# A change to a kernel

A Trainium2 kernel in Tile. Each change is traced through the code before it is run; then its result is given, and at the end why.

## The inputs

From the reference program:

~~~python
D_MODEL = 1024
BATCH = 1
SEQ = 512
DEPTH = 2
N_MIXERS = 3
N_SSD_LAYERS = (DEPTH + 2) // N_MIXERS
N_S5_LAYERS = (DEPTH + 1) // N_MIXERS
N_DSA_LAYERS = DEPTH // N_MIXERS
NORM_EPS = 1e-6
FFN_DIM = 2816
SSD_INNER = 2 * D_MODEL
SSD_HEAD_DIM = 64
SSD_HEADS = SSD_INNER // SSD_HEAD_DIM
SSD_GROUPS = 8
SSD_HEADS_PER_GROUP = SSD_HEADS // SSD_GROUPS
SSD_STATE = 128
SSD_CONV = 4
SSD_CONV_DIM = SSD_INNER + 2 * SSD_GROUPS * SSD_STATE
SSD_PROJ = SSD_INNER + SSD_CONV_DIM + SSD_HEADS
SCAN_CHUNK_MAX = 256
S5_GROUP_WIDTH = 16
S5_GROUPS = D_MODEL // S5_GROUP_WIDTH
S5_STATE = 64
ATTN_HEADS = 16
ATTN_HEAD_DIM = D_MODEL // ATTN_HEADS
IDX_HEADS = 8
IDX_DIM = 64
TOPK_MAX = 256
QUERY_BLOCK = 128
ROPE_THETA = 10000.0
DSA_Q = ATTN_HEADS * ATTN_HEAD_DIM
DSA_PROJ = DSA_SPLITS[-1] + IDX_HEADS
kernel_name = "hybrid_ssd_s5_dsa_macaron"
~~~

The reference program's inputs, by name, type and shape:

~~~text
x: float32 [1, 512, 1024]
ffn1_norm: float32 [2, 1024]
ffn1_w_in: float32 [2, 1024, 5632]
ffn1_w_out: float32 [2, 2816, 1024]
mix_norm: float32 [2, 1024]
ffn2_norm: float32 [2, 1024]
ffn2_w_in: float32 [2, 1024, 5632]
ffn2_w_out: float32 [2, 2816, 1024]
ssd_in_proj: float32 [1, 1024, 6176]
ssd_conv_w: float32 [1, 4, 4096]
ssd_conv_b: float32 [1, 4096]
ssd_dt_bias: float32 [1, 32]
ssd_a_log: float32 [1, 32]
ssd_d: float32 [1, 32]
ssd_gate_norm: float32 [1, 2048]
ssd_out_proj: float32 [1, 2048, 1024]
s5_b_re: float32 [1, 64, 64, 16]
s5_b_im: float32 [1, 64, 64, 16]
s5_c_re: float32 [1, 64, 16, 64]
s5_c_im: float32 [1, 64, 16, 64]
s5_lam_re: float32 [1, 64, 64]
s5_lam_im: float32 [1, 64, 64]
s5_log_step: float32 [1, 64]
s5_d: float32 [1, 1024]
s5_glu_w: float32 [1, 1024, 2048]
s5_glu_b: float32 [1, 2048]
dsa_in_proj: float32 [0, 1024, 1736]
dsa_out_proj: float32 [0, 1024, 1024]
final_norm: float32 [1024]
~~~

## The kernel

This version passes the check below. Parts that the changes do not touch are left out, as marked.

~~~python
import math
from contextlib import ExitStack
import concourse.bass as bass
import concourse.tile as tile
from concourse import mybir
from concourse.masks import make_identity
from concourse._compat import with_exitstack
F32 = mybir.dt.float32
F32R = mybir.dt.float32r
I32 = mybir.dt.int32
AF = mybir.ActivationFunctionType
OP = mybir.AluOpType
AX = mybir.AxisListType
T = 512
D = 1024
KD = 8
FF = 2816
FT = 22
FH = 11
NG = 8
EPS = 1e-6
MAGIC = 12582912.0
MAN = {mybir.EngineType.PE}
STAGES = ["f1_0", "ssd", "f2_0", "f1_1", "s5", "f2_1"]
@with_exitstack
def trunk_kernel(ctx, tc, x, ffn1_norm, ffn1_w_in, ffn1_w_out, mix_norm, ffn2_norm, ffn2_w_in, ffn2_w_out,
# ... lines 27 to 30 left out
    V, S, G, PE = nc.vector, nc.scalar, nc.gpsimd, nc.tensor
    const = ctx.enter_context(tc.tile_pool(name="const", bufs=1))
    wpool = ctx.enter_context(tc.tile_pool(name="wpool", bufs=3))
    hpool = ctx.enter_context(tc.tile_pool(name="hpool", bufs=8))
    work = ctx.enter_context(tc.tile_pool(name="work", bufs=2))
    psum = ctx.enter_context(tc.tile_pool(name="psum", bufs=4, space=bass.MemoryType.PSUM))
    dram = ctx.enter_context(tc.tile_pool(name="dram", bufs=1, space=bass.MemoryType.DRAM))
    def mm_ps():
        return psum.tile([128, 512], F32, tag="mm", name="mm", bufs=4)
    def aux_ps():
        return psum.tile([128, 512], F32, tag="aux", name="aux", bufs=4)
    def rows_ap(src, r0, n, w=128):
        return bass.AP(tensor=src.tensor, offset=src.offset + r0 * w, ap=[[w, n], [1, w]])
    ident = const.tile([128, 128], F32, name="ident")
    G.memset(ident, 0.0)
    make_identity(nc, ident)
    identr = const.tile([128, 128], F32R, name="identr")
    V.tensor_copy(identr, ident)
    ones = const.tile([128, 128], F32, name="ones")
    V.memset(ones, 1.0)
    kmask = const.tile([128, 16], F32, name="kmask")
    V.tensor_reduce(kmask, ident.rearrange("p (k q) -> p k q", q=8), axis=AX.X, op=OP.add)
    qres = const.tile([128, 8], F32, name="qres")
    V.tensor_reduce(qres, ident.rearrange("p (k q) -> p q k", q=8), axis=AX.X, op=OP.add)
    qsel = const.tile([128, 128], F32, name="qsel")
    V.tensor_copy(qsel.rearrange("p (c q) -> p c q", q=8), qres[:, None, :].to_broadcast([128, 16, 8]))
    perm = const.tile([128, 128], F32, name="perm")
    V.tensor_copy(perm.rearrange("p (c q) -> p c q", q=8), ident.rearrange("p (q c) -> p c q", q=8))
    xT = [const.tile([128, T], F32, name=f"xT{d}") for d in range(KD)]
    xin_es = ExitStack()
    xin = xin_es.enter_context(tc.tile_pool(name="xin", bufs=1))
    xt4 = xin.tile([128, 4, D], F32, name="xt4")
# ... lines 63 to 65 left out
    vrow = [xin.tile([n, 128], F32, name=f"vrow{i}") for i, n in enumerate((104, 128, 18, 16))]
    cols = [const.tile([128, v.shape[0]], F32, name=f"cols{i}") for i, v in enumerate(vrow)]
    C = {"f1": (3, 0), "cw": (1, 0), "sd": (2, 0), "dtb": (2, 16), "al": (2, 17)}
    def cols_of(i):
        n = vrow[i].shape[0]
        p = aux_ps()
        PE.transpose(p[:, :n], vrow[i], ident[0:n, 0:n])
        V.tensor_copy(cols[i], p[:, :n])
# ... lines 74 to 82 left out
    sdr = xin.tile([16, 2], F32, name="sdr")
# ... lines 84 to 88 left out
    def col(nm, j=0, n=1):
        i, r0 = C[nm]
        return cols[i][:, r0 + j:r0 + j + n]
    def newton_rsqrt(ps4, n, scale):
        v = work.tile([128, 16], F32, name="nw_v")[:, :n]
        hv = work.tile([128, 16], F32, name="nw_h")[:, :n]
        y = work.tile([128, 16], F32, name="nw_y")[:, :n]
        a = work.tile([128, 16], F32, name="nw_a")[:, :n]
        V.tensor_scalar(v, ps4, scale, EPS, op0=OP.mult, op1=OP.add)
        V.tensor_scalar(hv, v, -0.5, None, op0=OP.mult)
        V.tensor_scalar(a.bitcast(I32), v.bitcast(I32), 1, None, op0=OP.logical_shift_right)
        V.tensor_scalar(y.bitcast(I32), a.bitcast(I32), -1, 0x5f3759df, op0=OP.mult, op1=OP.add)
        for _ in range(3):
# ... lines 102 to 104 left out
        return y
    def compact_sum(accs, p=None, first=True, last=True):
        p = p or aux_ps()
        for i, acc in enumerate(accs):
            for c in range(4):
                for q in range(4):
                    PE.matmul(p[q * 32:(q + 1) * 32, c:c + 1], acc[:, c * 128 + q * 32:c * 128 + q * 32 + 32],
                              ones[:, 0:1], start=first and i == 0 and c == 0, stop=last and i == len(accs) - 1,
                              skip_group_check=True)
        return p
    def bcast_rows(y4):
        p = aux_ps()
        for c in range(4):
            PE.transpose(p[:, c * 128:(c + 1) * 128], y4[:, c:c + 1].to_broadcast([128, 128]), ident)
        return p
    class Prep:
        def __init__(self, kind, gain, sink=None):
            self.kind, self.gain, self.sink = kind, gain, sink
            self.H, self.L = [None] * KD, [None] * KD
            self.acc = None
        def square(self, d):
            sq = work.tile([128, T], F32, name="sq")
            S.activation(sq, xT[d], AF.Square)
            if d == 0:
                self.acc = work.tile([128, T], F32, name="acc", bufs=1)
                V.tensor_copy(self.acc, sq)
            elif d < KD - 1:
                V.tensor_tensor(self.acc, self.acc, sq, op=OP.add)
            else:
                self.ps = compact_sum([self.acc, sq])
        def take(self, d):
            g = col(self.gain[0], self.gain[1] + d)
            if self.kind == "hilo":
                h = hpool.tile([128, T], F32R, name="hH")
                S.activation(h, xT[d], AF.Copy, scale=g)
                lo = hpool.tile([128, T], F32R, name="hL")
                V.scalar_tensor_tensor(lo, xT[d], g, h.bitcast(F32), op0=OP.mult, op1=OP.subtract)
                self.H[d], self.L[d] = h, lo
                self.square(d)
            else:
                self.square(d)
                self.sink(d, g)
        def finish(self):
            self.y4 = newton_rsqrt(self.ps[:, 0:4], 4, 1.0 / D)
            if self.kind == "hilo":
                self.rbc = work.tile([128, T], F32, name="rbc")
                S.copy(self.rbc, bcast_rows(self.y4))
    def load_w(src, kt, eng=None):
        st = wpool.tile([128, KD, 128], F32, name="wst", bufs=4)[:, :kt]
        (eng or nc.sync).dma_start(st, src.rearrange("(k p) c -> p k c", p=128))
        return split_w(st, kt)
    def split_w(st, kt):
        hi = wpool.tile([128, KD, 128], F32R, name="whi", bufs=3)[:, :kt]
        S.copy(hi, st)
        lo = wpool.tile([128, KD, 128], F32R, name="wlo", bufs=3)[:, :kt]
        V.tensor_tensor(lo, st, hi.bitcast(F32), op=OP.subtract)
        return hi, lo
    def proj(ps, w, H, L, first=True, last=True):
        hi, lo = w
        n = len(H)
        for k in range(n):
            PE.matmul(ps, hi[:, k], H[k], start=first and k == 0, stop=False)
            PE.matmul(ps, hi[:, k], L[k], start=False, stop=False)
            PE.matmul(ps, lo[:, k], H[k], start=False, stop=last and k == n - 1)
    def ffn(pr, w_in, w_out, nxt, fill=()):
        fill = list(fill)
        def pop():
            if fill:
                fill.pop(0)()
        with tc.tile_pool(name="ffn", bufs=2) as fp:
            for half in range(2):
                AH, AL = [], []
                for f in range(half * FH, half * FH + FH):
                    pg, pu = mm_ps(), mm_ps()
                    wg = load_w(w_in[:, f * 128:(f + 1) * 128], KD)
                    proj(pg, wg, pr.H, pr.L)
                    wu = load_w(w_in[:, FF + f * 128:FF + (f + 1) * 128], KD)
                    proj(pu, wu, pr.H, pr.L)
                    gt = fp.tile([128, T], F32, name="gt")
                    V.tensor_tensor(gt, pg, pr.rbc, op=OP.mult)
                    sg = fp.tile([128, T], F32, name="sg")
                    S.activation(sg, gt, AF.Silu)
                    up = fp.tile([128, T], F32, name="up")
                    V.tensor_tensor(up, pu, pr.rbc, op=OP.mult)
                    V.tensor_tensor(up, up, sg, op=OP.mult)
                    ah = fp.tile([128, T], F32R, name="ah", bufs=FH)
                    S.copy(ah, up)
                    al = fp.tile([128, T], F32R, name="al", bufs=FH)
                    V.tensor_tensor(al, up, ah.bitcast(F32), op=OP.subtract)
                    AH.append(ah)
                    AL.append(al)
                    pop()
                f0 = half * FH * 128
                for d in range(KD):
                    po = mm_ps()
                    for a, b in ((0, 6), (6, FH)):
                        w = load_w(w_out[f0 + a * 128:f0 + b * 128, d * 128:(d + 1) * 128], b - a)
                        proj(po, w, AH[a:b], AL[a:b], first=a == 0, last=b == FH)
                    V.scalar_tensor_tensor(xT[d], po, 0.5, xT[d], op0=OP.mult, op1=OP.add)
                    if half == 1:
                        nxt.take(d)
                    pop()
            while fill:
                fill.pop(0)()
        nxt.finish()
    def ssd(pr, nxt):
        w_in, w_out = ssd_in_proj[0], ssd_out_proj[0]
        with ExitStack() as es:
            sc = es.enter_context(tc.tile_pool(name="ssdc", bufs=1))
            sp = es.enter_context(tc.tile_pool(name="ssd", bufs=2))
            wd = wpool.tile([128, KD, 128], F32, name="wst", bufs=4)
# ... lines 216 to 220 left out
            v = sp.tile([128, T], F32, name="y")
            V.tensor_tensor(v, pd, pr.rbc, op=OP.mult)
            V.tensor_scalar(v, v, col("dtb"), None, op0=OP.add)
            ax = sp.tile([128, T], F32, name="m")
            V.scalar_tensor_tensor(ax, v, -1.0, v, op0=OP.mult, op1=OP.max)
            ex = sp.tile([128, T], F32, name="m")
            S.activation(ex, ax, AF.Exp, scale=-1.0)
            w1 = sp.tile([128, T], F32, name="cv")
            V.tensor_scalar(w1, ex, 1.0, None, op0=OP.add)
            ln = sp.tile([128, T], F32, name="y")
            S.activation(ln, w1, AF.Ln)
            rw = sp.tile([128, T], F32, name="m")
# ... lines 233 to 235 left out
            dt = sp.tile([128, T], F32, name="m")
            V.scalar_tensor_tensor(dt, v, 0.0, ln, op0=OP.max, op1=OP.add)
            V.tensor_tensor(dt, dt, w1, op=OP.subtract)
            acol = sc.tile([128, 1], F32, name="acol")
            S.activation(acol, col("al"), AF.Exp)
            V.tensor_scalar(acol, acol, -1.0, None, op0=OP.mult)
            dA = sp.tile([128, T], F32, name="y")
            V.tensor_scalar(dA, dt, acol, None, op0=OP.mult)
            rst = sp.tile([128, 4, 128], F32, tag="cb", name="rst", bufs=1)
            V.memset(rst, 1.0)
            V.memset(rst[:, :, 0:1], 0.0)
            cs = sp.tile([128, T], F32, name="y")
            V.tensor_tensor_scan(cs, rst.rearrange("p a b -> p (a b)"), dA, 0.0, op0=OP.mult, op1=OP.add)
            cse = sc.tile([128, 4], F32, name="cse")
            V.tensor_copy(cse, cs[:, 127::128])
            ew = sp.tile([128, T], F32, name="cv")
# ... lines 252 to 254 left out
            dce = sc.tile([128, 4], F32, name="dce")
            S.activation(dce, cse, AF.Exp)
            pack = sp.tile([128, T], F32, name="m")
# ... lines 258 to 260 left out
            tok = sc.tile([128, 4, 128], F32, name="tok")
            cshl = sc.tile([128, T], F32R, name="cshl")
            S.copy(cshl, cs)
            V.tensor_tensor(cshl[32:64], cs[32:64], cshl[32:64].bitcast(F32), op=OP.subtract)
            sel = sc.tile([128, 32], F32R, name="sel")
# ... lines 266 to 268 left out
            mneg = sc.tile([128, 128], F32R, name="mneg")
            mf = sp.tile([128, 128], F32, name="mf", bufs=1)
# ... lines 271 to 274 left out
            dd = sp.tile([32, 4, 32], F32, name="dd", bufs=1)
            V.tensor_tensor(dd, ident[0:32, None, 0:32].to_broadcast([32, 4, 32]),
                            dce[0:32, :, None].to_broadcast([32, 4, 32]), op=OP.mult)
            decS = sc.tile([128, 4, 32], F32, name="decS")
            def dt_tok():
                ptk = aux_ps()
                for c in range(4):
                    PE.transpose(ptk[:, c * 128:(c + 1) * 128], pack[:, c * 128:(c + 1) * 128], ident)
                V.tensor_copy(tok.rearrange("p a b -> p (a b)"), ptk)
                pds = aux_ps()
                PE.matmul(pds[:, :128], ones[0:32], dd.rearrange("p a b -> p (a b)"), start=True, stop=True)
                V.tensor_copy(decS.rearrange("p a b -> p (a b)"), pds[:, :128])
            def conv(ct):
# ... lines 288 to 290 left out
                raw = sp.tile([128, T + 4], F32, name="raw")
                G.memset(raw[:, 0:4], 0.0)
                V.tensor_tensor(raw[:, 4:], p, pr.rbc, op=OP.mult)
                cv = sp.tile([128, T], F32, name="cv")
# ... lines 295 to 299 left out
            def silu(cv, ct, nm):
                o = sp.tile([128, T], F32, name=nm)
                S.activation(o, cv, AF.Silu, bias=col("cb", ct))
                return o
            YH, YL = [None] * 16, [None] * 16
            pend = []
            def pop():
                if pend:
                    pend.pop(0)()
            def out_rows(a, b, last=False):
                for d in range(KD):
                    po = mm_ps()
                    proj(po, load_w(w_out[a * 128:b * 128, d * 128:(d + 1) * 128], b - a), YH[a:b], YL[a:b])
                    V.tensor_tensor(xT[d], po, xT[d], op=OP.add)
                    if last:
                        nxt.take(d)
                    pop()
            def gate(ct, nm):
                p = mm_ps()
                proj(p, load_w(w_in[:, ct * 128:(ct + 1) * 128], KD), pr.H, pr.L)
                z = sp.tile([128, T], F32, name="cv")
                V.tensor_tensor(z, p, pr.rbc, op=OP.mult)
                sz = sp.tile([128, T], F32, name=nm)
                S.activation(sz, z, AF.Silu)
                return sz
            def scan(g, BT, CT, XS, SZ):
                st = {}
                def head():
# ... lines 328 to 331 left out
                    st["cb"] = sp.tile([128, T], F32, name="cb", bufs=1)
                    S.copy(st["cb"], pcb)
                    dtx = sp.tile([128, 4, 256], F32, name="dtx", bufs=1)
                    wx = sp.tile([128, 3, 256], F32, name="wx", bufs=1)
# ... lines 336 to 351 left out
                    btok = sp.tile([128, 384], F32, name="btok", bufs=1)
                    S.copy(btok, pbt[:, :384])
                    st["dtx"], st["wx"], st["bt"] = dtx, wx, btok
                def states():
                    SS = [None] * 4
# ... lines 357 to 360 left out
                    for c in range(3):
                        sn = sp.tile([128, 256], F32, name=f"st{c + 1}", bufs=1)
# ... lines 363 to 372 left out
                def decay(e):
                    M = []
                    for hh in range(2):
# ... lines 376 to 379 left out
                        m = sp.tile([128, T], F32, name="m")
# ... lines 381 to 386 left out
                def outp(e):
                    M = st["M", e]
                    selp = sp.tile([128, 2, 64], F32R, name="selp")
# ... lines 390 to 393 left out
                    ecs = sp.tile([128, T], F32, name="ecs")
# ... lines 395 to 407 left out
                    y = sp.tile([128, T], F32, name="y")
# ... lines 409 to 411 left out
                    sq = work.tile([128, T], F32, name="sq")
                    S.activation(sq, y, AF.Square)
                    st["y", e], st["sq", e] = y, sq
                def norm():
                    st["r"] = newton_rsqrt(compact_sum([st["sq", 0], st["sq", 1]])[:, 0:4], 4, 1.0 / 256)
                def final():
                    pb = bcast_rows(st["r"])
                    for e in range(2):
                        yn = st["y", e]
                        V.scalar_tensor_tensor(yn, yn, col("gn", 2 * g + e), pb, op0=OP.mult, op1=OP.mult)
                        yh = sp.tile([128, T], F32R, name="yh", bufs=8)
                        S.copy(yh, yn)
                        yl = sp.tile([128, T], F32R, name="yl", bufs=8)
                        V.tensor_tensor(yl, yn, yh.bitcast(F32), op=OP.subtract)
                        YH[2 * g + e], YL[2 * g + e] = yh, yl
                def both(*fs):
                    return lambda: [f() for f in fs]
# ... lines 429 to 432 left out
            for g in range(NG):
                BT = silu(conv(16 + g), 16 + g, "BT")
                pop()
                CT = silu(conv(24 + g), 24 + g, "CT")
                pop()
                XS, SZ = [], []
# ... lines 439 to 461 left out
    s5 = {}
    def s5_setup(pp, part):
        if part == 0:
            s5["H"] = dram.tile([128, 64, 128], F32, name="d_H")
            s5["P"] = dram.tile([128, 64, 256], F32, name="d_P")
            s5["t"] = [dram.tile([128, 2, 8, 64], F32, name=f"d_t{i}") for i in range(8)]
        d_H, d_P, d_t = s5["H"], s5["P"], s5["t"]
        st = {}
        def sm(nm, n=64):
            return pp.tile([128, n], F32, name="p_" + nm, bufs=1)
        def tt(o, a, b, op):
            V.tensor_tensor(o, a, b, op=op)
# ... lines 474 to 490 left out
        def load():
            st["step"] = sm("step")
            G.dma_start(st["step"], bass.AP(tensor=s5_log_step.tensor, offset=s5_log_step.offset, ap=[[0, 128], [1, 64]]))
            lrow = pp.tile([64, 2, 2, 64], F32, name="p_lrow", bufs=1)
# ... lines 495 to 503 left out
            sg = pp.tile([128, 2], F32, name="p_sg", bufs=1)
# ... lines 505 to 508 left out
        def load_bc(i):
            gs = slice(i * 8, i * 8 + 8)
            for nm, top, bot in (("B1", s5_b_re, s5_b_im), ("B2", s5_b_im, s5_b_re)):
                st[nm, i] = pp.tile([128, 8, 16], F32, name="p_" + nm, bufs=2)
# ... lines 513 to 515 left out
            crow = pp.tile([128, 3, 64], F32, name="p_crow", bufs=2)
# ... lines 517 to 521 left out
            st["C", i] = pp.tile([128, 2, 8, 16], F32, name="p_C", bufs=2)
            S.copy(st["C", i].rearrange("p a g c -> p (a g c)"), p[:, 0:256])
        def load_d():
            drow = pp.tile([64, 16], F32, name="p_drow", bufs=1)
# ... lines 526 to 528 left out
            dT = pp.tile([16, 64], F32, name="p_dT", bufs=1)
            V.tensor_copy(dT, p[0:16, 0:64])
            st["dT"] = dT
            zz = pp.tile([16, 112], F32, name="p_zz", bufs=1)
# ... lines 533 to 536 left out
        def lam():
# ... lines 538 to 565 left out
            PR = pp.tile([128, 9, 64], F32, name="p_PR", bufs=1)
            PI = pp.tile([128, 9, 64], F32, name="p_PI", bufs=1)
# ... lines 568 to 571 left out
            tA = pp.tile([128, 8, 64], F32, name="p_tA", bufs=1)
            def cmul(oR, oI, aR, aI, bR, bI, t_):
                tt(oR, aR, bR, OP.mult)
                tt(t_, aI, bI, OP.mult)
                tt(oR, oR, t_, OP.subtract)
                tt(oI, aR, bI, OP.mult)
                tt(t_, aI, bR, OP.mult)
                tt(oI, oI, t_, OP.add)
# ... lines 580 to 601 left out
            ER = pp.tile([128, 8, 64], F32, tag="p_w", name="p_ER", bufs=5)
            EI = pp.tile([128, 8, 64], F32, tag="p_w", name="p_EI", bufs=5)
            cmul(ER, EI, PR[:, 0:8], PI[:, 0:8], c0r[:, None, :].to_broadcast([128, 8, 64]),
                 c0i[:, None, :].to_broadcast([128, 8, 64]), tA)
            for nm, e in (("ER", ER), ("EI", EI)):
                st[nm] = pp.tile([128, 64, 8], F32, name="p_r" + nm, bufs=1)
# ... lines 608 to 612 left out
            s5["rho"] = const.tile([128, 64], F32, name="rho")
            V.tensor_copy(s5["rho"], ea)
            V.tensor_scalar(s, s, st["sg"][:, 0:1], None, op0=OP.mult)
            def usq(cc, ss):
                tt(t, cc, ss, OP.mult)
                tt(cc, cc, cc, OP.mult)
                tt(d1, ss, ss, OP.mult)
                tt(den, cc, d1, OP.add)
                tt(cc, cc, d1, OP.subtract)
                V.tensor_scalar(den, den, -1.0, 2.0, op0=OP.mult, op1=OP.add)
                tt(cc, cc, den, OP.mult)
                V.scalar_tensor_tensor(ss, t, 2.0, den, op0=OP.mult, op1=OP.mult)
            for _ in range(3):
                usq(c, s)
            UC = pp.tile([128, 6, 64], F32, name="p_UC", bufs=1)
            US = pp.tile([128, 2, 6, 64], F32, name="p_US", bufs=1)
# ... lines 629 to 635 left out
            V.tensor_scalar(PR.rearrange("p a b -> p (a b)"), PR.rearrange("p a b -> p (a b)"), st["sg"][:, 0:1], None, op0=OP.mult)
# ... lines 637 to 639 left out
        def tables(i):
            gs = slice(i * 8, i * 8 + 8)
            cs = pp.tile([128, 2, 8, 64], F32, name="p_cs", bufs=2)
            tb = pp.tile([128, 2, 8, 32], F32, name="p_tb", bufs=1)
# ... lines 644 to 657 left out
        def ops(i):
            gs = slice(i * 4, i * 4 + 4)
            Ht = pp.tile([128, 4, 16, 8], F32, tag="p_w", name="p_Ht", bufs=5)
            t2 = pp.tile([128, 4, 9, 16], F32, tag="p_w", name="p_t2", bufs=5)
            def bm(a, m):
                return a[:, :, gs].rearrange("p m g -> p g m")[:, :, :, None].to_broadcast([128, 4, m, 16])
            def bc(a, m):
                return a[:, :, None, :].to_broadcast([128, 4, m, 16])
            def be(a):
                return a[:, gs][:, :, None, :].to_broadcast([128, 4, 16, 8])
            def bb(a):
                return a[:, :, :, None].to_broadcast([128, 4, 16, 8])
# ... lines 670 to 678 left out
            G9 = pp.tile([128, 4, 9, 16], F32, tag="p_w", name="p_G9", bufs=5)
# ... lines 680 to 683 left out
        def ops_pe(i):
# ... lines 685 to 691 left out
            hs = pp.tile([128, 4, 128], F32, tag="p_w", name="p_hs", bufs=5)
# ... lines 693 to 698 left out
            if i % 2 == 0:
                st["ks"] = pp.tile([16, 8, 128], F32, name="p_ks", bufs=1)
# ... lines 701 to 711 left out
        def save():
            for nm in keep:
                s5[nm] = dram.tile(list(st[nm].shape), F32, name="d_" + nm)
                G.dma_start(s5[nm], st[nm])
        def restore():
            for nm, n in zip(keep, (576, 576, 512, 512)):
                t_ = pp.tile([128, n], F32, name="p_" + nm, bufs=1)
                v = s5[nm]
                st[nm] = t_.rearrange("p (a b) -> p a b", a=v.shape[1])
                nc.sync.dma_start(st[nm], v)
            load_d()
# ... lines 723 to 729 left out
    def s5_sink(d, g):
        hp = s5["up"].tile([128, 8, 64], F32, name="s5u")
        S.activation(hp.rearrange("p q k -> p k q"), xT[d].rearrange("p (k q) -> p k q", q=8), AF.Copy, scale=g)
        if "u" not in s5:
            s5["u"] = [dram.tile([128, 8, 64], F32, name=f"d_u{i}") for i in range(KD)]
            s5["y"] = [dram.tile([128, 8, 64], F32, name=f"d_y{i}") for i in range(KD)]
        nc.scalar.dma_start(s5["u"][d], hp)
    fl = lambda a: a.rearrange("p g k -> p (g k)")
    gs8 = lambda i: slice(i * 8, i * 8 + 8)
    s5_ops = {}
    def ops_for(i):
        if i not in s5_ops:
            sp = s5["op"]
            tb = sp.tile([128, 2, 8, 64], F32, name="tb", bufs=2)
            nc.sync.dma_start(tb, s5["t"][i])
            H = sp.tile([128, 8, 128], F32, name="opH", bufs=3)
            nc.sync.dma_start(H, s5["H"][:, gs8(i)])
            P_ = sp.tile([128, 8, 256], F32, name="opP", bufs=2)
            nc.sync.dma_start(P_, s5["P"][:, gs8(i)])
            s5_ops[i] = tb, H, P_
        return s5_ops[i]
    def s5_stage(pr, nxt):
        with ExitStack() as es:
            sp = es.enter_context(tc.tile_pool(name="s5", bufs=2))
            rm = sp.tile([128, 4, 16], F32, name="rm", bufs=1)
            V.tensor_tensor(rm, kmask[:, None, :].to_broadcast([128, 4, 16]),
                            pr.y4[:, :, None].to_broadcast([128, 4, 16]), op=OP.mult)
            p = aux_ps()
            PE.matmul(p[:, 0:64], qsel, rm.rearrange("p a b -> p (a b)"), start=True, stop=True)
            rL = sp.tile([128, 64], F32, name="rL", bufs=1)
            V.tensor_copy(rL, p[:, 0:64])
            NR = 2
            res = {}
            def glu_cols(j):
                c0 = (j % 2) * D + (j // 2) * 128
                return s5_glu_w[0, :, c0:c0 + 128]
            def res_w(j):
                st = wpool.tile([128, KD, 128], F32, name="wst", bufs=4)
                G.dma_start(st, glu_cols(j).rearrange("(k p) c -> p k c", p=128))
                hi = [hpool.tile([128, 4, 128], F32R, tag="hH", name="hH") for _ in range(2)]
                lo = [hpool.tile([128, 4, 128], F32R, tag="hL", name="hL") for _ in range(2)]
                for i in range(2):
                    S.copy(hi[i], st[:, 4 * i:4 * i + 4])
                    V.tensor_tensor(lo[i], st[:, 4 * i:4 * i + 4], hi[i].bitcast(F32), op=OP.subtract)
                res[j] = (mm_ps(), hi, lo)
            GH, GL = [], []
            def scan_in(i):
                U = sp.tile([128, 8, 64], F32, name="U", bufs=3)
                nc.sync.dma_start(U, s5["u"][i].rearrange("(g c) q k -> (c q) g k", c=16))
                V.tensor_tensor(U, U, rL[:, None, :].to_broadcast([128, 8, 64]), op=OP.mult)
                tb, W, P_ = ops_for(i)
                rh = sp.tile([128, 8, 64], F32, name="rh")
                G.memset(rh[:, :, 0:1], 0.0)
                G.tensor_copy(rh[:, :, 1:], s5["rho"][:, gs8(i)][:, :, None].to_broadcast([128, 8, 63]))
                pb = aux_ps()
                for g in range(8):
                    s = slice(g * 64, g * 64 + 64)
                    for hf in range(2):
                        m = slice(hf * 64, hf * 64 + 64)
                        PE.matmul(pb[m, s], W[:, g, m], U[:, g], start=True, stop=True)
                z1 = sp.tile([128, T], F32, name="z1")
                z2 = sp.tile([128, T], F32, name="z2")
                S.copy(z2[0:64], pb[64:128])
                S.copy(z2[64:128], pb[0:64])
                V.tensor_tensor(z1, pb, fl(tb[:, 0]), op=OP.mult)
                V.tensor_tensor(z2, z2, fl(tb[:, 1]), op=OP.mult)
                V.tensor_tensor(z1, z1, z2, op=OP.add)
                z = sp.tile([128, 8, 64], F32, name="z", bufs=1)
                V.tensor_tensor_scan(fl(z), fl(rh), z1, 0.0, op0=OP.mult, op1=OP.add)
                return U, tb, P_, z
            def scan_out(i, U, tb, P_, z):
                v1 = sp.tile([128, 8, 64], F32, name="v1")
                v2 = sp.tile([128, 8, 64], F32, name="v2", bufs=1)
                G.memset(v1[:, :, 0:1], 0.0)
                S.copy(v2[0:64, :, 1:64], z[64:128, :, 0:63])
                S.copy(v2[64:128, :, 1:64], z[0:64, :, 0:63])
                V.tensor_tensor(v1[:, :, 1:64], z[:, :, 0:63], tb[:, 0, :, 0:63], op=OP.mult)
                V.tensor_tensor(v2[:, :, 1:64], v2[:, :, 1:64], tb[:, 1, :, 0:63], op=OP.mult)
                V.tensor_tensor(v1[:, :, 1:64], v1[:, :, 1:64], v2[:, :, 1:64], op=OP.subtract)
                py = aux_ps()
                for g in range(8):
                    for hf in range(2):
                        o = py[hf * 64:(hf + 1) * 64, g * 64:g * 64 + 64]
                        PE.matmul(o, P_[:, g, 128 + hf * 64:192 + hf * 64], U[:, g], start=True, stop=False)
                        PE.matmul(o, P_[:, g, hf * 64:64 + hf * 64], v1[:, g], start=False, stop=True)
                gy = sp.tile([128, 8, 64], F32, tag="gy", name="gy", bufs=3)
                S.activation(fl(gy), py, AF.Gelu_apprx_tanh)
                pp = aux_ps()
                PE.matmul(pp, perm, fl(gy), start=True, stop=True)
                gq = sp.tile([128, 8, 64], F32, tag="gy", name="gq", bufs=3)
                S.copy(fl(gq), pp)
                nc.sync.dma_start(s5["y"][i].rearrange("(g c) q k -> (c q) g k", c=16), gq)
                gn = sp.tile([128, T], F32, tag="gy", name="gn", bufs=3)
                nc.sync.dma_start(gn, fl(s5["y"][i]))
                gh = sp.tile([128, T], F32R, name="gh", bufs=8)
                S.copy(gh, gn)
                gl = sp.tile([128, T], F32R, name="gl", bufs=8)
                V.tensor_tensor(gl, gn, gh.bitcast(F32), op=OP.subtract)
                GH.append(gh)
                GL.append(gl)
            def glu_k(i):
                for j in range(2 * NR):
                    ps, hi, lo = res[j]
                    proj(ps, (hi[i // 4][:, i % 4:i % 4 + 1], lo[i // 4][:, i % 4:i % 4 + 1]), GH[i:i + 1], GL[i:i + 1],
                         first=i == 0, last=i == KD - 1)
            def glu_out(d, pv, pg):
                sg = sp.tile([128, T], F32, tag="z1", name="sg")
                S.activation(sg, pg, AF.Sigmoid, bias=col("gb", 8 + d))
                V.scalar_tensor_tensor(sg, pv, col("gb", d), sg, op0=OP.add, op1=OP.mult)
                xv = xT[d].rearrange("p (k q) -> p q k", q=8)
                V.tensor_tensor(xv, xv, sg.rearrange("p (q k) -> p q k", q=8), op=OP.add)
                nxt.take(d)
            pend = None
            for j in range(2 * NR):
                res_w(j)
            for i in range(KD):
                a = scan_in(i)
                if pend:
                    scan_out(i - 1, *pend)
                if i >= 3:
                    glu_k(i - 3)
                pend = a
            scan_out(KD - 1, *pend)
            for i in range(KD - 3, KD):
                glu_k(i)
            for d in range(NR):
                glu_out(d, res[2 * d][0], res[2 * d + 1][0])
            for d in range(NR, KD):
                pp = []
                for j in (2 * d, 2 * d + 1):
                    pp.append(aux_ps() if d in (2, 3) else mm_ps())
# ... lines 861 to 864 left out
    def fin_sink(d, g):
        if "o" not in fin:
            fin["o"] = fin["p"].tile([128, 4, D], F32, name="fo", bufs=1)
        xg = fin["p"].tile([128, T], F32, name="xg")
        S.activation(xg, xT[d], AF.Copy, scale=g)
        p = aux_ps()
        for t in range(4):
            PE.transpose(p[:, t * 128:(t + 1) * 128], xg[:, t * 128:(t + 1) * 128], ident)
        V.tensor_copy(fin["o"][:, :, d * 128:(d + 1) * 128], p.rearrange("p (t c) -> p t c", t=4))
    def prep_for(st):
        if st is None:
            fin["p"] = ctx.enter_context(tc.tile_pool(name="fin", bufs=2))
            return Prep("final", ("fin", 0), fin_sink)
        if st == "ssd":
            return Prep("hilo", ("mix", 0))
        if st == "s5":
            s5["up"] = ctx.enter_context(tc.tile_pool(name="s5u", bufs=2))
            return Prep("s5", ("mix", 8), s5_sink)
        L = int(st[-1])
        return Prep("hilo", (st[:2], 8 * L))
# ... lines 885 to 900 left out
        before = [s for s in stages[:stages.index("s5")] if s[0] == "f"]
        s5_pre = before[-3:-1]
    op_es = ExitStack()
    for i, s in enumerate(stages[:-1]):
        pr, prep = prep, prep_for(stages[i + 1])
        nxt = prep
# ... lines 907 to 909 left out
        elif s == "s5":
            s5_stage(pr, nxt)
            op_es.close()
        else:
            L = int(s[-1])
            wi, wo = (ffn1_w_in, ffn1_w_out) if s[:2] == "f1" else (ffn2_w_in, ffn2_w_out)
            if s in s5_pre:
                with tc.tile_pool(name="pre", bufs=2) as pp:
                    ffn(pr, wi[L], wo[L], nxt, fill=s5_setup(pp, s5_pre.index(s)))
            elif stages[i + 1] == "s5":
                s5["op"] = op_es.enter_context(tc.tile_pool(name="s5op", bufs=2))
                ffn(pr, wi[L], wo[L], nxt, fill=[lambda: None] * 6 + [lambda: ops_for(0), lambda: ops_for(1)])
# ... lines 922 to 926 left out
_INS = ["x", "ffn1_norm", "ffn1_w_in", "ffn1_w_out", "mix_norm", "ffn2_norm", "ffn2_w_in", "ffn2_w_out",
# ... lines 928 to 930 left out
_OUTS = [((1, 512, 1024), "float32")]
def kernel(**inputs):
# ... lines 933 to 939 left out
    for name in _INS:
        a = _np.ascontiguousarray(inputs[name])
        arrays[f"in_{name}_dram"] = a
        args.append(nc.dram_tensor(f"in_{name}_dram", a.shape, _mybir.dt.from_np(a.dtype), kind="ExternalInput").ap())
    for i, (shape, dtype) in enumerate(_OUTS):
        dt = _mybir.dt.from_np(_np.dtype(dtype))
        args.append(nc.dram_tensor(f"out_{i}_dram", shape, dt, kind="ExternalOutput").ap())
# ... lines 947 to 951 left out
~~~

## The check

Each version is built for the chip and then run in the instruction-level simulator with its race detector on. The run must end, and the outputs must be finite and agree with the reference within bounds. A version can fail by a data race, a semaphore race, a deadlock, NaN or inf, wrong values, a read of memory that it has not written, or a refusal by the build. The simulator fills memory that was never written with NaN and refuses most reads of bytes that still belong to an earlier tile. Tile gives a tile its slot at its first write; tiles of one tag take their slots in the order in which the code first writes them, while other ready work may be reordered; a deadlock over slots is found when the kernel is built. The race detector takes semaphore waits and drains, with what follows from them, as order. Queue order serves between TensorE's matmuls and transposes, except in the row-tile case below; on another engine it does not order a compute instruction's write after an earlier compute instruction's read, whatever the distance. It also counts as data races, when nothing orders them, two engines on one PSUM bank and 32-partition quadrant, reads included; two matmuls from different row tiles of one tiling mode into one bank and quadrant; and two Pool instructions in which different Q7 cores both read or both write the same 16 partitions, the cores being counted from each operand's start partition. A wait on an engine's compute instruction covers its earlier compute instructions. Most reads of SBUF or PSUM bytes last written under another tensor's name are refused, padding included.

## Change 1, to the kernel above

~~~diff
--- before.py
+++ after.py
@@ -16,7 +16,7 @@
 KD = 8
 FF = 2816
 FT = 22
-FH = 11
+PARTS = ((0, 8), (8, 15), (15, 22))
 NG = 8
 EPS = 1e-6
 MAGIC = 12582912.0
@@ -54,8 +54,6 @@
     V.tensor_reduce(qres, ident.rearrange("p (k q) -> p q k", q=8), axis=AX.X, op=OP.add)
     qsel = const.tile([128, 128], F32, name="qsel")
     V.tensor_copy(qsel.rearrange("p (c q) -> p c q", q=8), qres[:, None, :].to_broadcast([128, 16, 8]))
-    perm = const.tile([128, 128], F32, name="perm")
-    V.tensor_copy(perm.rearrange("p (c q) -> p c q", q=8), ident.rearrange("p (q c) -> p c q", q=8))
     xT = [const.tile([128, T], F32, name=f"xT{d}") for d in range(KD)]
     xin_es = ExitStack()
     xin = xin_es.enter_context(tc.tile_pool(name="xin", bufs=1))
@@ -172,9 +170,9 @@
             if fill:
                 fill.pop(0)()
         with tc.tile_pool(name="ffn", bufs=2) as fp:
-            for half in range(2):
+            for a, b in PARTS:
                 AH, AL = [], []
-                for f in range(half * FH, half * FH + FH):
+                for f in range(a, b):
                     pg, pu = mm_ps(), mm_ps()
                     wg = load_w(w_in[:, f * 128:(f + 1) * 128], KD)
                     proj(pg, wg, pr.H, pr.L)
@@ -182,26 +180,22 @@
                     proj(pu, wu, pr.H, pr.L)
                     gt = fp.tile([128, T], F32, name="gt")
                     V.tensor_tensor(gt, pg, pr.rbc, op=OP.mult)
-                    sg = fp.tile([128, T], F32, name="sg")
-                    S.activation(sg, gt, AF.Silu)
+                    S.activation(gt, gt, AF.Silu)
                     up = fp.tile([128, T], F32, name="up")
                     V.tensor_tensor(up, pu, pr.rbc, op=OP.mult)
-                    V.tensor_tensor(up, up, sg, op=OP.mult)
-                    ah = fp.tile([128, T], F32R, name="ah", bufs=FH)
+                    V.tensor_tensor(up, up, gt, op=OP.mult)
+                    ah = fp.tile([128, T], F32R, name="ah", bufs=8)
                     S.copy(ah, up)
-                    al = fp.tile([128, T], F32R, name="al", bufs=FH)
+                    al = fp.tile([128, T], F32R, name="al", bufs=8)
                     V.tensor_tensor(al, up, ah.bitcast(F32), op=OP.subtract)
                     AH.append(ah)
                     AL.append(al)
                     pop()
-                f0 = half * FH * 128
                 for d in range(KD):
                     po = mm_ps()
-                    for a, b in ((0, 6), (6, FH)):
-                        w = load_w(w_out[f0 + a * 128:f0 + b * 128, d * 128:(d + 1) * 128], b - a)
-                        proj(po, w, AH[a:b], AL[a:b], first=a == 0, last=b == FH)
+                    proj(po, load_w(w_out[a * 128:b * 128, d * 128:(d + 1) * 128], b - a), AH, AL)
                     V.scalar_tensor_tensor(xT[d], po, 0.5, xT[d], op0=OP.mult, op1=OP.add)
-                    if half == 1:
+                    if b == FT:
                         nxt.take(d)
                     pop()
             while fill:
@@ -732,53 +726,56 @@
         S.activation(hp.rearrange("p q k -> p k q"), xT[d].rearrange("p (k q) -> p k q", q=8), AF.Copy, scale=g)
         if "u" not in s5:
             s5["u"] = [dram.tile([128, 8, 64], F32, name=f"d_u{i}") for i in range(KD)]
-            s5["y"] = [dram.tile([128, 8, 64], F32, name=f"d_y{i}") for i in range(KD)]
         nc.scalar.dma_start(s5["u"][d], hp)
     fl = lambda a: a.rearrange("p g k -> p (g k)")
     gs8 = lambda i: slice(i * 8, i * 8 + 8)
-    s5_ops = {}
-    def ops_for(i):
-        if i not in s5_ops:
+    s5_in, s5_out = {}, {}
+    def in_ops(i):
+        if i not in s5_in:
             sp = s5["op"]
-            tb = sp.tile([128, 2, 8, 64], F32, name="tb", bufs=2)
+            U = sp.tile([128, 8, 64], F32, name="U", bufs=4)
+            H = sp.tile([128, 8, 128], F32, name="opH", bufs=2)
+            nc.sync.dma_start(H, s5["H"][:, gs8(i)])
+            nc.sync.dma_start(U, s5["u"][i].rearrange("(g c) q k -> (c q) g k", c=16))
+            tb = sp.tile([128, 2, 8, 64], F32, name="tb", bufs=3)
             nc.sync.dma_start(tb, s5["t"][i])
-            H = sp.tile([128, 8, 128], F32, name="opH", bufs=3)
-            nc.sync.dma_start(H, s5["H"][:, gs8(i)])
-            P_ = sp.tile([128, 8, 256], F32, name="opP", bufs=2)
-            nc.sync.dma_start(P_, s5["P"][:, gs8(i)])
-            s5_ops[i] = tb, H, P_
-        return s5_ops[i]
+            s5_in[i] = U, H, tb
+        return s5_in[i]
+    def out_ops(i, h):
+        if (i, h) not in s5_out:
+            P_ = s5["op"].tile([128, 4, 256], F32, name="opP", bufs=5)
+            nc.sync.dma_start(P_, s5["P"][:, i * 8 + h * 4:i * 8 + h * 4 + 4])
+            s5_out[i, h] = P_
+        return s5_out[i, h]
+    NR = 2
+    res = {}
+    def glu_cols(j):
+        c0 = (j % 2) * D + (j // 2) * 128
+        return s5_glu_w[0, :, c0:c0 + 128]
+    def res_w(j):
+        st = wpool.tile([128, KD, 128], F32, name="wst", bufs=4)
+        nc.sync.dma_start(st, glu_cols(j).rearrange("(k p) c -> p k c", p=128))
+        hi = [hpool.tile([128, 4, 128], F32R, tag="hH", name="hH") for _ in range(2)]
+        lo = [hpool.tile([128, 4, 128], F32R, tag="hL", name="hL") for _ in range(2)]
+        for i in range(2):
+            S.copy(hi[i], st[:, 4 * i:4 * i + 4])
+            V.tensor_tensor(lo[i], st[:, 4 * i:4 * i + 4], hi[i].bitcast(F32), op=OP.subtract)
+        res[j] = (hi, lo)
     def s5_stage(pr, nxt):
         with ExitStack() as es:
             sp = es.enter_context(tc.tile_pool(name="s5", bufs=2))
-            rm = sp.tile([128, 4, 16], F32, name="rm", bufs=1)
+            rm = s5["op"].tile([128, 4, 16], F32, name="rm", bufs=1)
             V.tensor_tensor(rm, kmask[:, None, :].to_broadcast([128, 4, 16]),
                             pr.y4[:, :, None].to_broadcast([128, 4, 16]), op=OP.mult)
             p = aux_ps()
             PE.matmul(p[:, 0:64], qsel, rm.rearrange("p a b -> p (a b)"), start=True, stop=True)
-            rL = sp.tile([128, 64], F32, name="rL", bufs=1)
+            rL = s5["op"].tile([128, 64], F32, name="rL", bufs=1)
             V.tensor_copy(rL, p[:, 0:64])
-            NR = 2
-            res = {}
-            def glu_cols(j):
-                c0 = (j % 2) * D + (j // 2) * 128
-                return s5_glu_w[0, :, c0:c0 + 128]
-            def res_w(j):
-                st = wpool.tile([128, KD, 128], F32, name="wst", bufs=4)
-                G.dma_start(st, glu_cols(j).rearrange("(k p) c -> p k c", p=128))
-                hi = [hpool.tile([128, 4, 128], F32R, tag="hH", name="hH") for _ in range(2)]
-                lo = [hpool.tile([128, 4, 128], F32R, tag="hL", name="hL") for _ in range(2)]
-                for i in range(2):
-                    S.copy(hi[i], st[:, 4 * i:4 * i + 4])
-                    V.tensor_tensor(lo[i], st[:, 4 * i:4 * i + 4], hi[i].bitcast(F32), op=OP.subtract)
-                res[j] = (mm_ps(), hi, lo)
-            GH, GL = [], []
-            def scan_in(i):
-                U = sp.tile([128, 8, 64], F32, name="U", bufs=3)
-                nc.sync.dma_start(U, s5["u"][i].rearrange("(g c) q k -> (c q) g k", c=16))
+            GH, GL = [None] * KD, [None] * KD
+            def scan(i):
+                U, W, tb = in_ops(i)
                 V.tensor_tensor(U, U, rL[:, None, :].to_broadcast([128, 8, 64]), op=OP.mult)
-                tb, W, P_ = ops_for(i)
-                rh = sp.tile([128, 8, 64], F32, name="rh")
+                rh = sp.tile([128, 8, 64], F32, name="rh", bufs=1)
                 G.memset(rh[:, :, 0:1], 0.0)
                 G.tensor_copy(rh[:, :, 1:], s5["rho"][:, gs8(i)][:, :, None].to_broadcast([128, 8, 63]))
                 pb = aux_ps()
@@ -787,76 +784,87 @@
                     for hf in range(2):
                         m = slice(hf * 64, hf * 64 + 64)
                         PE.matmul(pb[m, s], W[:, g, m], U[:, g], start=True, stop=True)
-                z1 = sp.tile([128, T], F32, name="z1")
-                z2 = sp.tile([128, T], F32, name="z2")
-                S.copy(z2[0:64], pb[64:128])
-                S.copy(z2[64:128], pb[0:64])
+                z1 = sp.tile([128, T], F32, name="z1", bufs=1)
+                z2 = sp.tile([128, 8, 64], F32, name="z2")
+                S.copy(fl(z2)[0:64], pb[64:128])
+                S.copy(fl(z2)[64:128], pb[0:64])
                 V.tensor_tensor(z1, pb, fl(tb[:, 0]), op=OP.mult)
-                V.tensor_tensor(z2, z2, fl(tb[:, 1]), op=OP.mult)
-                V.tensor_tensor(z1, z1, z2, op=OP.add)
+                V.tensor_tensor(fl(z2), fl(z2), fl(tb[:, 1]), op=OP.mult)
+                V.tensor_tensor(z1, z1, fl(z2), op=OP.add)
                 z = sp.tile([128, 8, 64], F32, name="z", bufs=1)
                 V.tensor_tensor_scan(fl(z), fl(rh), z1, 0.0, op0=OP.mult, op1=OP.add)
-                return U, tb, P_, z
-            def scan_out(i, U, tb, P_, z):
                 v1 = sp.tile([128, 8, 64], F32, name="v1")
-                v2 = sp.tile([128, 8, 64], F32, name="v2", bufs=1)
+                v2 = sp.tile([128, 8, 64], F32, name="z2")
                 G.memset(v1[:, :, 0:1], 0.0)
                 S.copy(v2[0:64, :, 1:64], z[64:128, :, 0:63])
                 S.copy(v2[64:128, :, 1:64], z[0:64, :, 0:63])
                 V.tensor_tensor(v1[:, :, 1:64], z[:, :, 0:63], tb[:, 0, :, 0:63], op=OP.mult)
                 V.tensor_tensor(v2[:, :, 1:64], v2[:, :, 1:64], tb[:, 1, :, 0:63], op=OP.mult)
                 V.tensor_tensor(v1[:, :, 1:64], v1[:, :, 1:64], v2[:, :, 1:64], op=OP.subtract)
-                py = aux_ps()
-                for g in range(8):
-                    for hf in range(2):
-                        o = py[hf * 64:(hf + 1) * 64, g * 64:g * 64 + 64]
-                        PE.matmul(o, P_[:, g, 128 + hf * 64:192 + hf * 64], U[:, g], start=True, stop=False)
-                        PE.matmul(o, P_[:, g, hf * 64:64 + hf * 64], v1[:, g], start=False, stop=True)
-                gy = sp.tile([128, 8, 64], F32, tag="gy", name="gy", bufs=3)
-                S.activation(fl(gy), py, AF.Gelu_apprx_tanh)
-                pp = aux_ps()
-                PE.matmul(pp, perm, fl(gy), start=True, stop=True)
-                gq = sp.tile([128, 8, 64], F32, tag="gy", name="gq", bufs=3)
-                S.copy(fl(gq), pp)
-                nc.sync.dma_start(s5["y"][i].rearrange("(g c) q k -> (c q) g k", c=16), gq)
-                gn = sp.tile([128, T], F32, tag="gy", name="gn", bufs=3)
-                nc.sync.dma_start(gn, fl(s5["y"][i]))
-                gh = sp.tile([128, T], F32R, name="gh", bufs=8)
-                S.copy(gh, gn)
-                gl = sp.tile([128, T], F32R, name="gl", bufs=8)
-                V.tensor_tensor(gl, gn, gh.bitcast(F32), op=OP.subtract)
-                GH.append(gh)
-                GL.append(gl)
+                return U, v1
+            def mix(i, ins, gy):
+                for h in range(2):
+                    py = aux_ps()
+                    for w, first in ((128, True), (0, False)):
+                        for g in range(4):
+                            for e in range(2):
+                                PE.matmul(py[e * 64:e * 64 + 64, g * 128:g * 128 + 128], ins[e][0 if first else 1][:, h * 4 + g],
+                                          out_ops(i + e, h)[:, g, w:w + 128], start=first and g == 0,
+                                          stop=not first and g == 3, skip_group_check=True)
+                    S.activation(gy[:, :, h * 4:h * 4 + 4].rearrange("p q g c -> p g q c"),
+                                 py.rearrange("p (g q c) -> p g q c", g=4, q=8), AF.Gelu_apprx_tanh)
+            def channels(i, gy):
+                for e in range(2):
+                    GH[i + e] = sp.tile([128, T], F32R, name="gh", bufs=8)
+                    GL[i + e] = sp.tile([128, T], F32R, name="gl", bufs=8)
+                for h in range(2):
+                    pt = aux_ps()
+                    for q in range(4):
+                        PE.transpose(pt[:, q * 128:q * 128 + 128], gy[:, h * 4 + q].rearrange("p g c -> p (g c)"), ident)
+                    pv = pt.rearrange("p (q e k) -> p q e k", q=4, e=2)
+                    for e in range(2):
+                        gh, gl = [t_[i + e][:, h * 256:h * 256 + 256].rearrange("p (q k) -> p q k", q=4) for t_ in (GH, GL)]
+                        S.copy(gh, pv[:, :, e])
+                        V.tensor_tensor(gl, pv[:, :, e], gh.bitcast(F32), op=OP.subtract)
+            rps = [mm_ps() for _ in range(2 * NR)]
             def glu_k(i):
                 for j in range(2 * NR):
-                    ps, hi, lo = res[j]
-                    proj(ps, (hi[i // 4][:, i % 4:i % 4 + 1], lo[i // 4][:, i % 4:i % 4 + 1]), GH[i:i + 1], GL[i:i + 1],
-                         first=i == 0, last=i == KD - 1)
+                    hi, lo = res[j]
+                    proj(rps[j], (hi[i // 4][:, i % 4:i % 4 + 1], lo[i // 4][:, i % 4:i % 4 + 1]), GH[i:i + 1],
+                         GL[i:i + 1], first=i == 0, last=i == KD - 1)
             def glu_out(d, pv, pg):
-                sg = sp.tile([128, T], F32, tag="z1", name="sg")
+                sg = sp.tile([128, T], F32, tag="z2", name="sg")
                 S.activation(sg, pg, AF.Sigmoid, bias=col("gb", 8 + d))
                 V.scalar_tensor_tensor(sg, pv, col("gb", d), sg, op0=OP.add, op1=OP.mult)
                 xv = xT[d].rearrange("p (k q) -> p q k", q=8)
                 V.tensor_tensor(xv, xv, sg.rearrange("p (q k) -> p q k", q=8), op=OP.add)
                 nxt.take(d)
-            pend = None
-            for j in range(2 * NR):
-                res_w(j)
-            for i in range(KD):
-                a = scan_in(i)
-                if pend:
-                    scan_out(i - 1, *pend)
-                if i >= 3:
+            ins = {}
+            for i in range(0, KD + 2, 2):
+                if i < KD:
+                    ins[i] = scan(i), scan(i + 1)
+                if i:
+                    gy = sp.tile([128, 8, 8, 16], F32, name="gy", bufs=1)
+                    mix(i - 2, ins[i - 2], gy)
+                if i >= 4:
+                    glu_k(i - 4)
                     glu_k(i - 3)
-                pend = a
-            scan_out(KD - 1, *pend)
-            for i in range(KD - 3, KD):
+                if i:
+                    channels(i - 2, gy)
+            p0, w0 = aux_ps(), load_w(glu_cols(2 * NR), KD, eng=G)
+            n0 = KD - 2
+            proj(p0, [w_[:, :n0] for w_ in w0], GH[:n0], GL[:n0], last=False)
+            for i in (KD - 2, KD - 1):
                 glu_k(i)
+            proj(p0, [w_[:, n0:] for w_ in w0], GH[n0:], GL[n0:], first=False)
             for d in range(NR):
-                glu_out(d, res[2 * d][0], res[2 * d + 1][0])
+                glu_out(d, rps[2 * d], rps[2 * d + 1])
             for d in range(NR, KD):
                 pp = []
                 for j in (2 * d, 2 * d + 1):
+                    if j == 2 * NR:
+                        pp.append(p0)
+                        continue
                     pp.append(aux_ps() if d in (2, 3) else mm_ps())
                     proj(pp[-1], load_w(glu_cols(j), KD, eng=G), GH, GL)
                 glu_out(d, *pp)
@@ -871,6 +879,7 @@
         for t in range(4):
             PE.transpose(p[:, t * 128:(t + 1) * 128], xg[:, t * 128:(t + 1) * 128], ident)
         V.tensor_copy(fin["o"][:, :, d * 128:(d + 1) * 128], p.rearrange("p (t c) -> p t c", t=4))
+    op_es, up_es = ExitStack(), ExitStack()
     def prep_for(st):
         if st is None:
             fin["p"] = ctx.enter_context(tc.tile_pool(name="fin", bufs=2))
@@ -878,7 +887,8 @@
         if st == "ssd":
             return Prep("hilo", ("mix", 0))
         if st == "s5":
-            s5["up"] = ctx.enter_context(tc.tile_pool(name="s5u", bufs=2))
+            s5["op"] = op_es.enter_context(tc.tile_pool(name="s5op", bufs=2))
+            s5["up"] = up_es.enter_context(tc.tile_pool(name="s5u", bufs=2))
             return Prep("s5", ("mix", 8), s5_sink)
         L = int(st[-1])
         return Prep("hilo", (st[:2], 8 * L))
@@ -900,7 +910,6 @@
     if "s5" in stages:
         before = [s for s in stages[:stages.index("s5")] if s[0] == "f"]
         s5_pre = before[-3:-1]
-    op_es = ExitStack()
     for i, s in enumerate(stages[:-1]):
         pr, prep = prep, prep_for(stages[i + 1])
         nxt = prep
@@ -908,7 +917,8 @@
             with tc.manual_schedule(engines=MAN):
                 ssd(pr, nxt)
         elif s == "s5":
-            s5_stage(pr, nxt)
+            with tc.manual_schedule(engines=MAN):
+                s5_stage(pr, nxt)
             op_es.close()
         else:
             L = int(s[-1])
@@ -917,8 +927,17 @@
                 with tc.tile_pool(name="pre", bufs=2) as pp:
                     ffn(pr, wi[L], wo[L], nxt, fill=s5_setup(pp, s5_pre.index(s)))
             elif stages[i + 1] == "s5":
-                s5["op"] = op_es.enter_context(tc.tile_pool(name="s5op", bufs=2))
-                ffn(pr, wi[L], wo[L], nxt, fill=[lambda: None] * 6 + [lambda: ops_for(0), lambda: ops_for(1)])
+                fill = [lambda: None] * 46
+                for j in range(2):
+                    for h in range(2):
+                        fill[24 + 4 * h + 2 * j] = lambda j=j, h=h: out_ops(j, h)
+                for j in range(2):
+                    fill[40 + 2 * j] = lambda j=j: in_ops(j)
+                fill[44] = lambda: out_ops(2, 0)
+                for j in range(2 * NR):
+                    fill[39 + 2 * j] = lambda j=j: res_w(j)
+                ffn(pr, wi[L], wo[L], nxt, fill=fill)
+                up_es.close()
             else:
                 ffn(pr, wi[L], wo[L], nxt)
     for t in range(4):
~~~

### Trace

1. Hunks in order.
- `FH` becomes `PARTS`, and `perm` goes.
- `ffn` runs three parts. `sg` merges into `gt`, and `ah`/`al` have 8 slots instead of 11.
- The DRAM buffer `d_y` goes. `ops_for` splits into `in_ops` (U 4, opH 2, tb 3) and `out_ops` (opP 5, half size).
- `res_w` moves out of the stage and loads on `nc.sync`. `rm` and `rL` move to pool `s5op`.
- `scan` merges `scan_in` with half of `scan_out`. rh and z1 get one slot, and v2 shares tag `z2`.
- `mix` and `channels` replace the permutation and the DRAM round trip. `rps` holds the four mm banks, `p0` one aux bank.
- Pools open in `prep_for`, `up_es` closes early, s5 gets a manual PE order, and the fill list is new.

2. FFN parts: 8, 7 and 7 tiles cover 0..22. `load_w(w_out[a * 128:b * 128, ...], b - a)` gives kt of 8, 7, 7, within KD = 8, and AH has the same length. With default flags `proj` starts at k = 0 and stops at k = n-1. Over three parts `xT[d]` adds 0.5·po three times, the same sum as before. Part 1's first `ah` waits for part 0's output products, which precede it in code. `S.activation(gt, gt, AF.Silu)` is elementwise in place. Nothing breaks.

3. Fill indices: pops number 22 + 24 = 46. Part 0 takes 0-15, part 1 takes 16-30, part 2 tiles take 31-37 and part 2 outputs take 38-45. `in_ops(0)` at 40 is d = 2 and needs `s5["u"]`, which `nxt.take(0)` made before pop 38. `in_ops(1)` at 42 is d = 4, and u[1] was written at d = 1. `out_ops` sits at 24, 26, 28, 30 and 44, and reads `s5["P"]`, created in the earlier setup stages. No entry overwrites another.

4. Can `res_w` at 39..45 block on hpool? Tag hH has 8 slots, full of f1_1's `pr.H`. Those are last read by tile 21 at index 37, and the s5 `Prep` takes no hH. Four calls use exactly 8 hH and 8 hL. Later `nxt.take(0)` needs a hH slot back; all `glu_k` precede `glu_out`, so it comes.

5. Pools: `s5op`, then `s5u`, then `ffn` open; they close as ffn, s5u, then s5, then s5op. That is last-in first-out. s5op holds 8 + 8 + 12 + 20 KiB plus 512 bytes, against 36 KiB before, while ffn falls from 56 to 40 KiB. In the stage, s5 falls from 64.5 to 50 KiB. Total need falls in both places.

6. Slots under the fixed PE order. PE sees pb(0), pb(1); then pb(2), pb(3), mix(0), channels(0); then pb(4), pb(5), mix(2), and so on.
- U: at i = 2, four are live in four slots; mix(0) frees two before scan(4).
- v1 has two slots. `G.memset(v1[:, :, 0:1], 0.0)` of scan(2) waits for mix(0), which PE places after pb(3). Does pb(3) need v1(2)? It needs U(3), opH(3) and an aux bank. U(3)'s multiply stands later in V's code, but V is not in `MAN`, so ready work moves ahead. The earlier version leaned on the same freedom: z had one slot and z(i) was written in code before the readers of z(i-1).
- rh and z1 are freed by the scan into z, which does not wait for v1. z(3) waits for v1(2), hence mix(0), but mix(0) needs neither.
- Tag `z2` order is z2(2), v2(2), z2(3), v2(3). v2(2) is written from z(2) without v1; z2(3) takes z2(2)'s slot. pb(3) can be emptied.
So no cycle forms.

7. opP: five slots. In mix(2), (3,0) takes (0,0)'s slot, then (2,1) and (3,1) take those of (1,0) and (0,1), all read in mix(0). (4,0) takes (1,1)'s. (5,0) needs (2,0), last read in mix(2) h = 0. Each wait points backward.

8. Flags in `mix`. For e = 0 and e = 1 the first matmul at g = 0 has start; each clears its own two quadrants of the bank. g = 1..3 at w = 128 find clear bits and overwrite, then w = 0 adds. The Trainium skill's PSUM page gives exactly this: `first_mm` clears the bank on the quadrants written, and a matmul without it overwrites where the bit is clear. Both e use all rows and differ only in column tile, so there is no row-tile conflict. The operands, U slice [128, 64] and P slice [128, 128], are legal.

9. Values in `mix`. Formerly the product was P.T·U with output row o; now U.T·P puts o on the free axis. The removed `perm` sent row q*16+c to c*8+q, so o = q*16+c, which `"p (g q c)"` with q = 8 reads. The partition is e*64+k. gy is [q, g, c] and `h * 4:h * 4 + 4` covers g; h = 0, 1 fill all eight.

10. Values in `channels`. Transposing `gy[:, h * 4 + q]` gives rows g*16+c and columns e*64+k, the channel order of the old `"(g c) q k"` store. `h * 256` with (q k) is column q*64+k. Both halves of each gh and gl are written before `glu_k`. V takes one PSUM input, legal. S and V reading one pt bank are serialized by Tile within a tensor. F32R tiles are written as F32R.

11. `glu_k` trips: i = 4 does 0, 1; i = 6 does 2, 3; i = 8 does 4, 5; then 6, 7. GH[0] comes from channels(0) at i = 2, and GH[6], GH[7] from i = 8. `p0` takes k 0..5 with `last=False`, then k 6, 7 with `first=False`; the interleaved `glu_k` write other banks.

12. Banks: rps hold four mm banks until glu_out(0) and (1). aux: p0, j = 5, then two for d = 3, four at most, and none needs a later PE result. From d = 4 mm banks are free again. Every aux bank inside the loop is emptied by S and V alone.

13. Unwritten bytes: v1 column 0 is memset and 1..63 computed; v2 column 0 is never read. `sg` in tag z2 is written whole. U is loaded before the multiply, and rL is written before its readers. The removed `d_y` took its DMA waits with it; its consumers now read pt and gy, which Tile tracks.

14. Left-out lines (s5 tail, setup bodies) are not guessed; any use of `FH` or `perm` there is unseen. The riskiest new access is the v1 write under fixed PE order, closed by `MAN = {mybir.EngineType.PE}` leaving V free; next is the shared start flag in `mix`, closed by `start=first and g == 0` for each e. No fault was found, so the forecast is a pass.

Verdict before the run: it passes the check (chance of passing: 81 in 100).

### Result

The version passed the check.

## Why change 1 passed

A near version deadlocked:

~~~text
DeadlockException: Deadlock detected!
Tile opP_13327 (needed by I-13328, InstDMACopy from kernel.py::747) is waiting for a slot of tag 'opP' (without tag= or offset=, a tile's tag is its name) of pool 's5op' (bufs=5); all of that tag's slots are held by opP_11918, opP_11978, opP_12038, opP_12098, opP_12900.
Tile U_13089 (needed by I-13092, InstDMACopy from kernel.py::739) is waiting for a slot of tag 'U' (without tag= or offset=, a tile's tag is its name) of pool 's5op' (bufs=2); all of that tag's slots are held by U_12728, U_12814.
[cut]
~~~

From that version to this one:

~~~diff
--- before.py
+++ after.py
@@ -734,5 +734,5 @@
         if i not in s5_in:
             sp = s5["op"]
-            U = sp.tile([128, 8, 64], F32, name="U", bufs=2)
+            U = sp.tile([128, 8, 64], F32, name="U", bufs=4)
             H = sp.tile([128, 8, 128], F32, name="opH", bufs=2)
             nc.sync.dma_start(H, s5["H"][:, gs8(i)])
@@ -785,5 +785,5 @@
                         m = slice(hf * 64, hf * 64 + 64)
                         PE.matmul(pb[m, s], W[:, g, m], U[:, g], start=True, stop=True)
-                z1 = sp.tile([128, T], F32, name="z1")
+                z1 = sp.tile([128, T], F32, name="z1", bufs=1)
                 z2 = sp.tile([128, 8, 64], F32, name="z2")
                 S.copy(fl(z2)[0:64], pb[64:128])
@@ -834,5 +834,5 @@
                          GL[i:i + 1], first=i == 0, last=i == KD - 1)
             def glu_out(d, pv, pg):
-                sg = sp.tile([128, T], F32, tag="z1", name="sg")
+                sg = sp.tile([128, T], F32, tag="z2", name="sg")
                 S.activation(sg, pg, AF.Sigmoid, bias=col("gb", 8 + d))
                 V.scalar_tensor_tensor(sg, pv, col("gb", d), sg, op0=OP.add, op1=OP.mult)
~~~

The tightest place is the PE order. `tc.manual_schedule(engines=MAN)` fixes PE in code order, and at i = 2 the line `ins[i] = scan(i), scan(i + 1)` puts the `pb` products of scans 2 and 3 ahead of `mix(i - 2, ins[i - 2], gy)`. `mix` still reads U(0) and U(1) as `ins[e][0 if first else 1]`, so four U tiles are live before any is released. `name="U", bufs=4` holds them.

The near version had `bufs=2`. Its message shows `U_13089` waiting while `U_12728` and `U_12814` hold both slots. These are likely U(2) against U(0) and U(1): U(2) needs mix(0), which PE places after the `pb` products that need U(2).

The `opP` line is likely a consequence. Five half-tiles are requested by the fills, and the sixth, likely (3, 0), needs one read by mix(0), which is blocked.

The slot rule comes from the message; the order comes from the code. The v1 tag has only two slots, but `pb` of scan 3 does not read v1, so mix(0) is reached without the third v1. The `opH` slots are released by the `pb` products themselves.

On a chip. No chip run of this version is shown, and a pass in the simulator leaves that open.

The trace in hindsight. No step that carries the forecast was found false. One clause of step 6 is too wide: the scan into z "does not wait for v1" fails for scan 3, since z has one slot and z(3) must wait for the v1(2) product that reads z(2), as the next sentence of the step says. Step 6 decided it: "four are live in four slots" is the count that the near version lacked, and its walk through v1, z, z1 and `z2` finds no return to mix(0). Step 7 recounts correctly: four `opP` fills at 24 to 30, one at 44, so (3, 0) is the sixth. The sums in step 5 also recount: 48 KiB plus 512 bytes, 40 and 50. Step 14 named the v1 write as riskiest; the near run points to U, which step 6 had already closed. The pass settles the doubt over left-out uses of `FH` and `perm`, and the in-bank accumulation of step 8 for the simulator only.

To carry over. When a loop under a fixed PE order issues the next pair's products before the products that last read the previous pair, count, for each tag that the next pair's products read, the live tiles across both pairs and compare with its `bufs`.
